# A change to a kernel

A Trainium2 kernel in raw Bass. Each change is traced through the code before it is run; then its result is given, and at the end why.

## The inputs

From the reference program:

~~~python
D_MODEL = 1024
BATCH = 1
SEQ = 256
DEPTH = 2
MEM_LEN = 256
MIX_WIDTH = D_MODEL
SSM_WIDTH = D_MODEL // 4
SSM_GROUP = 16
SSM_GROUPS = SSM_WIDTH // SSM_GROUP
SSM_STATE = 64
SSM_DT_MIN = 1e-3
SSM_DT_MAX = 1e-1
RET_HEADS = 4
RET_HEAD_DIM = D_MODEL // 16
RET_WIDTH = RET_HEADS * RET_HEAD_DIM
RET_CHUNK = 128
ROPE_BASE = 10000.0
SB_HEADS = 8
SB_HEAD_DIM = D_MODEL // 16
SB_WIDTH = SB_HEADS * SB_HEAD_DIM
SB_BLOCK = 128
IN_COLS = SSM_WIDTH + 4 * RET_WIDTH + 3 * SB_WIDTH
CROSS_HEADS = 4
CROSS_HEAD_DIM = D_MODEL // CROSS_HEADS
D_FF = ((8 * D_MODEL // 3 + 255) // 256) * 256
N_EXPERTS = 8
TOP_K = 2
N_DENSE = (DEPTH + 1) // 2
N_MOE = DEPTH // 2
NORM_EPS = 1e-6
GN_EPS = 1e-6
kernel_name = "hybrid_s5_retention_stickbreak_moe"
F32 = jnp.float32
~~~

The reference program's inputs, by name, type and shape:

~~~text
x: float32 [1, 256, 1024]
mem: float32 [1, 256, 1024]
mix_norm_w: float32 [2, 1024]
w_in: float32 [2, 1024, 2816]
ssm_lambda_re: float32 [2, 16, 64]
ssm_lambda_im: float32 [2, 16, 64]
ssm_b_re: float32 [2, 16, 64, 16]
ssm_b_im: float32 [2, 16, 64, 16]
ssm_c_re: float32 [2, 16, 16, 64]
ssm_c_im: float32 [2, 16, 16, 64]
ssm_d: float32 [2, 256]
ssm_log_dt: float32 [2, 16]
ssm_w_glu: float32 [2, 256, 256]
mix_out_gain: float32 [2, 1024]
w_out: float32 [2, 1024, 1024]
cross_norm_w: float32 [2, 1024]
mem_norm_w: float32 [1024]
w_cross_q: float32 [2, 1024, 1024]
w_cross_kv: float32 [2, 1024, 2048]
w_cross_o: float32 [2, 1024, 1024]
ffn_norm_w: float32 [2, 1024]
w_dense_gu: float32 [1, 1024, 5632]
w_dense_down: float32 [1, 2816, 1024]
w_router: float32 [1, 1024, 8]
w_expert_gu: float32 [1, 8, 1024, 5632]
w_expert_down: float32 [1, 8, 2816, 1024]
final_norm_w: float32 [1024]
~~~

## The kernel

This version passes the check below. Parts that the changes do not touch are left out, as marked.

~~~python
import math
from contextlib import ExitStack
import numpy as np
import concourse.bass as bass
from concourse import mybir
F32 = mybir.dt.float32
F32R = mybir.dt.float32r
I32 = mybir.dt.int32
ACT = mybir.ActivationFunctionType
ALU = mybir.AluOpType
AX_X = mybir.AxisListType.X
P = 128
D = 1024
S = 256
DEPTH = 2
KC = D // P
TT = S // P
EPS = 1e-6
SSM_W = 256
NT = 8
RH = 4
SH = 8
DH = 64
CH = 4
F = 2816
NJ = F // 256
NE = 8
SLOTS = 11
JOBS_E = 6 * NJ
SLOT = 1024
STAGES = 3
ROUND = 128
MASKED = -30000.0
TWO_PI_HI = 6.28125
TWO_PI_LO = 2 * math.pi - 6.28125
ROUNDER = 12582912.0
CONST = {}
_at = 0
for _name, _w in (("ident", 128), ("tri_ge", 128), ("ones", 128), ("tri_lt", 128), ("iota", 128),
                  ("group_mask", 128), ("neg_mask", 384), ("mask_bias", 384), ("decay", RH * 256),
                  ("rope_cos", 128), ("rope_sin", 128), ("first_key", 8), ("half", 128)):
    CONST[_name] = (_at, _at + _w)
    _at += _w
CONST_W = _at
ROW = {}
# ... lines 46 to 56 left out
ROWS = _at
def constants():
    c = np.zeros((P, CONST_W), np.float32)
    def put(name, a):
        c[:, CONST[name][0]:CONST[name][1]] = a.reshape(P, -1)
# ... lines 62 to 66 left out
    put("iota", np.tile(p, (P, 1)))
# ... lines 68 to 81 left out
    put("first_key", np.tile(8.0 - np.arange(8), (P, 1)))
# ... lines 83 to 86 left out
    def full(name, l, cb):
        jobs.extend([(name, l, cb, kq) for kq in range(4)])
    def swiglu(name):
        out = []
        for step in range(NJ + 2):
            if step < NJ:
                out += [(name + "_gu", step, kq) for kq in range(4)]
            if step >= 2:
                out += [(name + "_down", step - 2, k) for k in range(2)]
        return out
# ... lines 97 to 108 left out
def plan_banks():
    uses, count = {}, [0] * 8
    def use(bank, *key):
        uses[key] = (bank, count[bank])
        count[bank] += 1
    turn = [0]
    def rot(*key, among=range(8)):
        use(among[turn[0] % len(among)], *key)
        turn[0] += 1
# ... lines 118 to 149 left out
        turn[0] = 0
# ... lines 151 to 193 left out
    before = list(count)
    def expert(r):
        use(6, "xg", r, 0)
        use(7, "xg", r, 1)
        for step in range(NJ):
            use(2 + step % 2, "egu", r, step)
            use(4 + step % 2, "ehT", r, step)
        for n in range(2):
            use(n, "ey", r, n)
        for i in range(4):
            use((0, 1, 4, 5)[i], "eo", r, i)
    expert(0)
    per_expert = [count[b] - before[b] for b in range(8)]
    for b in range(8):
        count[b] = before[b] + NE * per_expert[b]
    turn[0] = 0
    for i in range(4):
        rot("scT", 1, i)
    expert(1)
    return uses, per_expert
def swiglu_order(engine, expert):
    _, blocks = plan_jobs()
    no = {k[0][7:] + str(k[1:]): n for n, k in enumerate(blocks)}
    items = [(float(i), "block", i) for i in range(JOBS_E)]
    for j in range(NJ):
        gu = no["gu" + str((j, 3))] + STAGES
        turn = no["down" + str((j - 1, 1))] if 1 <= j < NJ - 1 or (j == NJ - 1 and not expert) else \
            no["gu" + str((1, 3))] if j == 0 else no["down" + str((NJ - 3, 1))]
        turned = turn + STAGES
        if engine == "scalar":
            items.append((gu - 0.5, "silu", j))
            items.append((turned - (1.3 if j == NJ - 2 else 0.4), "hidden", j))
        else:
            items.append((gu + 0.5, "gated", j))
            items.append((turned - 0.3 if j == NJ - 2 else turned + 0.5, "hidden", j))
    return items
def expert_order(engine):
    items = swiglu_order(engine, True)
    if engine == "scalar":
        items += [(20.5, "scatter_matrix", 0), (-0.6, "gathered", 0)]
        items += [(JOBS_E + 1.5, "result", 0), (JOBS_E + 1.6, "result", 1)]
    else:
        items += [(-1.4, "tokens", 0), (-0.5, "tokens_rest", 0)]
        items += [(JOBS_E + 5.6 + 0.1 * (i % 2) + i // 2, "scattered", i) for i in range(4)]
    return items
SCALAR_DENSE, VECTOR_DENSE = swiglu_order("scalar", False), swiglu_order("vector", False)
SCALAR_EXPERT, VECTOR_EXPERT = expert_order("scalar"), expert_order("vector")
def schedule(items):
    return sorted(items, key=lambda x: x[0])
N_ROW_LOADS = 8 * DEPTH + 2
N_SSM_LOADS = 7
IN_COLS = {"u": 0, "rqk": 256, "rvg": 768, "sq": 1280, "sk": 1792, "sv": 2304}
def trunk(nc, a, out):
    jobs, expert_jobs = plan_jobs()
    job_no = {k: n for n, k in enumerate(jobs)}
    ejob_no = {k: n for n, k in enumerate(expert_jobs)}
    BASE = len(jobs)
    uses, per_expert = plan_banks()
    with ExitStack() as ctx:
        def sb(name, *shape, dt=F32):
            return ctx.enter_context(nc.sbuf_tensor(name, [P, *shape], dt))
        def sem(name):
            return ctx.enter_context(nc.semaphore(name))
        ps = ctx.enter_context(nc.psum_tensor("ps", [P, 8, 512], F32))
        split_at = -(-nc.sbuf_base // 32) * 32
        zone_b = sb("zone_b", NT, 2, S)
        ring = sb("ring", SLOTS, SLOT)
        w_hi = sb("w_hi", STAGES, SLOT, dt=F32R)
        w_lo = sb("w_lo", STAGES, SLOT, dt=F32R)
        h_hi = sb("h_hi", 2, 2, S, dt=F32R)
        h_lo = sb("h_lo", 2, 2, S, dt=F32R)
        x_hi = nc.alloc_sbuf_tensor_at("x_hi", [P, KC, S], F32R, offset=split_at)
        x_lo = nc.alloc_sbuf_tensor_at("x_lo", [P, KC, S], F32R, offset=split_at + 4 * KC * S)
        h = sb("h", TT, D)
        hs = sb("hs", TT, D)
        xT = sb("xT", KC, S)
        yT = sb("yT", KC, S)
        memT = sb("memT", KC, S)
        ckv = sb("ckv", 2, 2048)
        consts = sb("consts", CONST_W)
        rows_in = sb("rows_in", P)
        ldt = sb("ldt", DEPTH, NT)
        cols = sb("cols", P + DEPTH * NT)
        braw = sb("braw", 2, NT, 16)
        craw = sb("craw", 2, 2, 2, 64)
        wglu = sb("wglu", 2, 256)
        wrt = sb("wrt", KC, NE)
        sp = sb("sp", 20, DEPTH * NT)
        stat = sb("stat", 64)
        flag = sb("flag", 1, dt=I32)
        rot_tab = sb("rot_tab", 2, NT, S)
        zone_s = sb("zone_s", 6144)
        ptmp = sb("ptmp", 2, S)
        eps = sb("eps", 1)
        cstat = sb("cstat", 4)
        def c(name):
            return consts[:, CONST[name][0]:CONST[name][1]]
        ident, ones = c("ident"), c("ones")
        def col(name, l, i):
            r = ROW[name, l] + i
            return cols[:, r:r + 1]
        kT = ckv[:, 0, :].rearrange("p (c s) -> p c s", c=KC)
        vr = ckv[:, 1, :].rearrange("p (t d) -> p t d", t=TT)
        rqkT = ckv[:, 0, 0:1024].rearrange("p (c s) -> p c s", c=4)
        rvg = ckv[:, 0, 1024:2048].rearrange("p (t d) -> p t d", t=TT)
        rsc = ckv[:, 1, 0:768].rearrange("p (b s) -> p b s", b=2)
        ro = ckv[:, 1, 768:1280].rearrange("p (t d) -> p t d", t=TT)
        ro2 = ckv[:, 1, 1280:1792].rearrange("p (t d) -> p t d", t=TT)
        rqk = yT[:, 4:8, :].rearrange("p (t q) s -> p t (q s)", t=TT)
        rtmp = yT[:, 0:2, :].rearrange("p (x q) s -> p x (q s)", x=2)
        sqT = zone_s[:, 0:1024].rearrange("p (c s) -> p c s", c=4)
        skT = zone_s[:, 1024:2048].rearrange("p (c s) -> p c s", c=4)
        sv = zone_s[:, 2048:3072].rearrange("p (t d) -> p t d", t=TT)
        sa = zone_s[:, 3072:3840].rearrange("p (b s) -> p b s", b=2)
        slf = xT[:, 0:3, :].rearrange("p c s -> p (c s)").rearrange("p (b s) -> p b s", b=2)
        sw = xT[:, 3:6, :].rearrange("p c s -> p (c s)").rearrange("p (b s) -> p b s", b=2)
        uT = zone_s[:, 3840:4352].rearrange("p (c s) -> p c s", c=2)
        bb = zone_s[:, 4352:4864].rearrange("p (r i x) -> p r i x", r=2, i=NT)
        BT = zone_s[:, 4864:5376].rearrange("p (f r s) -> p f r s", f=2, r=2)
        CT = zone_s[:, 5376:5888].rearrange("p (f r s) -> p f r s", f=2, r=2)
        bbt = zone_s[:, 5888:6144].rearrange("p (r i x) -> p r i x", r=2, i=NT)
        yin = hs[:, 0, :].rearrange("p (r i s) -> p r i s", r=2, i=2)
        ysc = hs[:, 1, :].rearrange("p (r i s) -> p r i s", r=2, i=2)
        vtmp = yT[:, 2:4, :]
        rot_tmp = ckv[:, 1, :].rearrange("p (x i s) -> p x i s", x=2, i=NT)
        gT = zone_b[:, 0]
        glu_s = zone_b[:, 1]
        sq_a = zone_b[:, 2]
        sq_c = zone_b[:, 4:6].rearrange("p i r s -> p (i r) s")
        rstd_a = zone_b[:, 3, 0]
        rstd_c = zone_b[:, 3, 1]
        cqT = zone_b[:, 0:4].rearrange("p i r s -> p (i r) s")
        cp = zone_b[:, 4:6].rearrange("p i r s -> p i r s")
        cpT = zone_b[:, 6:8]
        sg = zone_s[:, 0:512].rearrange("p (b s) -> p b s", b=2)
        hh = zone_s[:, 512:1536].rearrange("p (b t s) -> p b t s", b=2, t=2)
        sel = rot_tab[:, 0].rearrange("p i s -> p (i s)")
        gsel = zone_b[:, 0:4].rearrange("p i r s -> p (i r s)")
        scT = rot_tab[:, 1].rearrange("p i s -> p (i s)")
        xg = zone_s[:, 2560:3584].rearrange("p (c s) -> p c s", c=KC)
        ye = zone_s[:, 3584:4608]
        sc_cur = zone_s[:, 4608:4864]
        rt = zone_s[:, 4864:5888].rearrange("p (n x) -> p n x", n=64)
        fin_w = yT[:, 0:4, :].rearrange("p c s -> p (c s)")
        sqj = yT[:, 4:8, :].rearrange("p c s -> p (c s)")
        landed = [sem(f"slot{s}_landed") for s in range(SLOTS)]
        bank_filled = [sem(f"bank{b}_filled") for b in range(8)]
        bank_free = [sem(f"bank{b}_free") for b in range(8)]
        consts_in, x_in, mem_in, rows_landed, ssm_in, router_in, finw_in, out_done = (
            sem(n) for n in ("consts_in", "x_in", "mem_in", "rows_landed", "ssm_in", "router_in", "finw_in", "out_done"))
        dve_step, act_step, pool_step = sem("dve_step"), sem("act_step"), sem("pool_step")
        names = ("eps_ready rstd_ready hs_ready sp_dt sp_range sp_sin sp_ready bb_ready rot_ready yin_im ysc_ready "
                 "x_re x_im rqk_ready rgn_sq rgn_rstd yb_ready sa_ready slf_ready sw_ready gelu_ready glu_ready sqa_ready "
                 "sqc_ready rstda rstdc ya_T yc_T cs_max cp_exp cp_ready gate_exp gate_in sel_ready gsel_ready mask_ready "
                 "flag_ready sg_ready sc_ready h_final final_ready ring_read hi_ready lo_ready stage_read xT_hi xT_lo hT_hi hT_lo xg_raw").split()
        s = {n: sem(n) for n in names}
        def bank(key):
            return ps[:, uses[key][0], :]
        def wait_filled(eng, *key, e=None):
            b, n = uses[key]
            eng.wait_ge(bank_filled[b], n + 1 if e is None else e * per_expert[b] + (n + 1))
        def wait_taken(eng, *key, e=None):
            b, n = uses[key]
            eng.wait_ge(bank_free[b], n + 1 if e is None else e * per_expert[b] + (n + 1))
        def free(ins, *key):
            ins.then_inc(bank_free[uses[key][0]], 1)
        class Chain:
            def __init__(self, eng, sem_, base=0):
                self.eng, self.sem, self.n = eng, sem_, base
            def do(self, ins):
                ins.then_inc(self.sem, 1)
                self.n += 1
                self.settle()
            def settle(self):
                self.eng.wait_ge(self.sem, self.n)
# ... lines 369 to 387 left out
        def dense_no(k):
            return job_no[k] - job_no["dense_gu", 0, 0]
        def stage_release(blocks, fill_gu, fill_down):
            out, n = [], 0
            for k in blocks:
                if k[0].endswith("_gu") and k[2] == 3:
                    out.append(fill_gu(k[1]))
                elif k[0].endswith("_down") and k[1:] == (NJ - 1, 1):
                    out.append(fill_down)
                else:
                    n += 1
                    out.append(n)
            return out, n
# ... lines 401 to 421 left out
        def slot_of(n):
            return ring[:, n % SLOTS, :]
        def start_load(sp_, n, src):
            dst = slot_of(n)
            if len(src.shape) == 4:
                dst = dst.rearrange("p (k g f) -> p k g f", k=2, g=2)
                for g in range(2):
                    sp_.dma_start(dst[:, :, g, :], src[:, :, g, :]).then_inc(landed[n % SLOTS], 16)
            else:
                if len(src.shape) == 3:
                    dst = dst.rearrange("p (k n) -> p k n", k=src.shape[1])
                sp_.dma_start(dst, src).then_inc(landed[n % SLOTS], 16)
        def parts(key):
            return 2 if key[0].endswith("_gu") else 1
# ... lines 436 to 443 left out
        def stage_free(eng, what, e=None, r=0):
            if isinstance(what, int):
                eng.wait_ge(s["stage_read"], what if e is None else e * READS + (READS * (1 + NE * r) + what))
            else:
                wait_filled(eng, *what, e=e)
        def experts(eng, order, do):
            items = schedule(order)
            def body(e, first, last):
                mine = [(at, what, j, 0) for at, what, j in items if 0 <= at < JOBS_E]
                before = [(at - JOBS_E, what, j, -1) for at, what, j in items if at >= JOBS_E and not first]
                after = [(at + JOBS_E, what, j, 1) for at, what, j in items if at < 0 and not last]
                for _, what, j, d in sorted(mine + before + after, key=lambda x: x[0]):
                    do[what](e + d, j)
                if last:
                    for at, what, j in items:
                        if at >= JOBS_E:
                            do[what](e, j)
# ... lines 461 to 466 left out
        def _(sync):
# ... lines 468 to 473 left out
            def wait_free(k):
                if k in dense_jobs:
                    sync.wait_ge(s["lo_ready"], dense_no(k) + 1)
                elif isinstance(release[k], int):
                    sync.wait_ge(s["ring_read"], release[k])
                else:
                    wait_filled(sync, *release[k])
# ... lines 481 to 483 left out
            def expert_source(i, e):
                k = expert_jobs[i]
                one = isinstance(e, int)
                if k[0] == "expert_gu":
                    w = a["w_expert_gu"][0].rearrange("e (k p) (g f) -> p e k g f", p=P, g=2)
                    kk, f = slice(2 * k[2], 2 * k[2] + 2), slice(256 * k[1], 256 * k[1] + 256)
                    return w[:, e, kk, :, f] if one else w[:, bass.ds(e, 1), kk, :, f].rearrange("p e k g f -> p (e k) g f")
                w = a["w_expert_down"][0].rearrange("e (j k p) n -> p e j k n", p=P, k=2)
                return w[:, e, k[1], k[2]] if one else w[:, bass.ds(e, 1), k[1], k[2]]
            def expert_round(r):
                def split(e, i):
                    sync.wait_ge(s["lo_ready"], e * JOBS_E + (JOBS_E * (1 + NE * r) + i + 1))
                for i in range(SLOTS):
                    if r == 0:
# ... lines 498 to 520 left out
        def _(pe):
            seen = [0] * 8
            def claim(*key, e=None, again=False):
                b, n = uses[key]
                if e is None:
                    assert seen[b] == n, key
                    seen[b] += 1
                    if n:
                        pe.wait_ge(bank_free[b], n)
                else:
                    pe.wait_ge(bank_free[b], e * per_expert[b] + n)
                return ps[:, b, :]
            def done(mm, *key):
                mm.then_inc(bank_filled[uses[key][0]], 1)
            def arrived(key):
                n = job_no[key]
                pe.wait_ge(landed[n % SLOTS], landed_at[n])
                return slot_of(n)
            def split_block(n, i):
                pe.wait_ge(s["lo_ready"], n + 1)
                return w_hi[:, i % STAGES, :], w_lo[:, i % STAGES, :]
            def product3(dst, x, x_rest, w, w_rest, first, last):
                nc.tensor.matmul(dst, x, w, start=first, stop=False, skip_group_check=True)
                nc.tensor.matmul(dst, x_rest, w, start=False, stop=False, skip_group_check=True)
                return nc.tensor.matmul(dst, x, w_rest, start=False, stop=last, skip_group_check=True)
            def transposes_of_rows(l, which, src):
                for i in range(4):
                    bk = claim("normT", l, which, i)
                    for cc in range(2):
                        for t in range(TT):
                            o = cc * 256 + t * P
                            ch = 2 * i + cc
                            mm = nc.tensor.transpose(bk[:, o:o + P], src[:, t, ch * P:(ch + 1) * P], ident)
                    done(mm, "normT", l, which, i)
            def rows_product(keys, lhs, name, l, cb, kc=KC):
                banks = [claim(*k) for k in keys]
                for kq in range(4):
# ... lines 558 to 567 left out
            def cols_product(keys, rhs, name, l, cb):
                ws = [arrived((name, l, cb, kq)).rearrange("p (k n) -> p k n", k=2) for kq in range(4)]
                for i, key in enumerate(keys):
                    bk = claim(*key)
                    for cc in range(2):
                        m = (2 * i + cc) * P
                        for kk in range(KC):
                            mm = nc.tensor.matmul(bk[:, cc * 256:cc * 256 + 256], ws[kk // 2][:, kk % 2, m:m + P],
                                                  rhs[:, kk, :], start=(kk == 0), stop=(kk == KC - 1))
                    done(mm, *key)
            def all_taken(*keys):
                for k in keys:
                    wait_taken(pe, *k)
            def xT_written(l, which):
                all_taken(*[("normT", l, which, i) for i in range(4)])
# ... lines 583 to 591 left out
            for l in range(DEPTH):
# ... lines 593 to 639 left out
                def ret_scores(hd):
                    bk = claim("rs", l, hd)
                    p0, cc = DH * (hd % 2), hd // 2
                    nc.tensor.matmul(bk[:, 0:256], rqkT[p0:p0 + DH, 2 + cc, 0:P], rqkT[p0:p0 + DH, cc, :], start=True, stop=True)
                    mm = nc.tensor.matmul(bk[:, 256:384], rqkT[p0:p0 + DH, 2 + cc, P:256], rqkT[p0:p0 + DH, cc, P:256],
                                          start=True, stop=True)
                    done(mm, "rs", l, hd)
                def ret_out(hd):
                    wait_taken(pe, "rs", l, hd)
                    sc, o = rsc[:, hd % 2], DH * hd
                    nc.tensor.matmul(ob[:, o:o + DH], sc[:, 0:P], rvg[:, 0, o:o + DH], start=True, stop=True)
                    nc.tensor.matmul(ob[:, 256 + o:256 + o + DH], sc[:, P:256], rvg[:, 0, o:o + DH], start=True, stop=False)
                    return nc.tensor.matmul(ob[:, 256 + o:256 + o + DH], sc[:, 256:384], rvg[:, 1, o:o + DH],
                                            start=False, stop=True)
# ... lines 654 to 741 left out
                def cross_scores(hd):
                    bk = claim("cs", l, hd)
                    for t in range(TT):
                        for k in range(2):
                            mm = nc.tensor.matmul(bk[:, 256 * t:256 * t + 256], cqT[:, 2 * hd + k, t * P:(t + 1) * P],
                                                  kT[:, 2 * hd + k, :], start=(k == 0), stop=(k == 1))
                    done(mm, "cs", l, hd)
# ... lines 749 to 775 left out
                if l == 0:
                    pe.wait_ge(s["xT_hi"], 1)
                    pe.wait_ge(s["xT_lo"], 1)
                    for step in range(NJ + 2):
                        if step < NJ:
# ... lines 781 to 811 left out
                        if 1 <= step <= NJ:
                            j = step - 1
                            for t in range(TT):
                                wait_taken(pe, "gu", j, t)
                                bk = claim("hT", j, t)
                                for k in range(2):
# ... lines 818 to 835 left out
            def expert_round(r):
# ... lines 837 to 846 left out
                def gather(e):
                    for i in range(2):
                        bk = claim("xg", r, i, e=e)
                        for x in range(4):
                            ch = 4 * i + x
                            for t in range(TT):
                                mm = nc.tensor.matmul(bk[:, x * P:(x + 1) * P], hs[:, t, ch * P:(ch + 1) * P],
                                                      sel[:, bass.ds(e * 256 + t * P, P)], start=(t == 0), stop=(t == 1))
                        done(mm, "xg", r, i)
                def gate_up(e, step):
                    bk = claim("egu", r, step, e=e)
                    for kq in range(4):
                        i = ejob_no["expert_gu", step, kq]
                        w, w_rest = (x.rearrange("p (k n) -> p k n", k=2) for x in split_block(e * JOBS_E + (first + i), i))
                        for k in range(2):
                            kk = 2 * kq + k
                            mm = product3(bk, x_hi[:, kk, 0:P], x_lo[:, kk, 0:P], w[:, k, :], w_rest[:, k, :],
                                          kk == 0, kk == KC - 1)
                        if kq < 3:
                            mm.then_inc(s["stage_read"], 1)
                    done(mm, "egu", r, step)
                def down(e, j):
                    for k in range(2):
# ... lines 870 to 881 left out
                        if (j, k) != (NJ - 1, 1):
                            mm.then_inc(s["stage_read"], 1)
                def turn(e, j):
                    wait_taken(pe, "egu", r, j, e=e)
                    bk = claim("ehT", r, j, e=e)
                    for k in range(2):
                        mm = nc.tensor.transpose(bk[:, k * P:(k + 1) * P], hh[:, j % 2, 0, k * P:(k + 1) * P], ident)
                    done(mm, "ehT", r, j)
                def scatter(e):
                    for n in range(2):
                        wait_taken(pe, "ey", r, n, e=e)
                    pe.wait_ge(s["sc_ready"], e + (1 + r * NE))
                    for i in range(4):
                        t, n = i // 2, i % 2
                        bk = claim("eo", r, i, e=e)
                        mm = nc.tensor.matmul(bk, sc_cur[:, t * P:(t + 1) * P], ye[:, 512 * n:512 * n + 512],
                                              start=True, stop=True)
                        done(mm, "eo", r, i)
                def gathered(e):
                    pe.wait_ge(s["xT_hi"], e + (2 + r * NE))
                    pe.wait_ge(s["xT_lo"], e + (2 + r * NE))
                def expert(e, last):
                    for step in range(1, NJ):
# ... lines 905 to 931 left out
        def _(act):
# ... lines 933 to 946 left out
            def load_ssm(l):
                for r, n in enumerate(("ssm_b_re", "ssm_b_im")):
                    act.dma_start(braw[:, r], a[n][l].rearrange("(i g) n x -> (g n) i x", g=2)).then_inc(ssm_in, 16)
                for r, n in enumerate(("ssm_c_re", "ssm_c_im")):
                    w = a[n][l].rearrange("(f g) x n -> (g x) f n", f=2)
                    for dup in range(2):
                        act.dma_start(craw[:, :, r, dup, :], w).then_inc(ssm_in, 16)
                act.dma_start(wglu[:, :, :], a["ssm_w_glu"][l].rearrange("(k p) n -> p k n", p=P)).then_inc(ssm_in, 16)
# ... lines 955 to 957 left out
            def row_norm(src, after=None, l=None):
# ... lines 959 to 972 left out
                ch.settle()
                nc.scalar.activation(stat[:, o:o + 2], stat[:, o + 2:o + 4], ACT.Exp, scale=-0.5).then_inc(s["rstd_ready"], 1)
            act.wait_ge(s["eps_ready"], 1)
            act.wait_ge(mem_in, 32)
            row_norm(memT.rearrange("p (t c) s -> p t (c s)", t=TT))
            wait_taken(act, "cols")
            nc.scalar.activation(sp[:, 1, :], cols[:, P:P + DEPTH * NT], ACT.Exp).then_inc(s["sp_dt"], 1)
            act.wait_ge(x_in, 16)
            row_norm(h)
# ... lines 982 to 987 left out
            for l in range(DEPTH):
                if l:
                    row_norm(h, "down")
                def evacuate(key, dst, scale=None):
                    wait_filled(act, *key)
                    if scale is None:
                        free(nc.scalar.copy(dst, bank(key)), *key)
                    else:
                        free(nc.scalar.mul(dst, bank(key), scale), *key)
                def two(dst, i):
                    return dst[:, 2 * i:2 * i + 2, :].rearrange("p c s -> p (c s)")
                evacuate(("u", l), uT.rearrange("p c s -> p (c s)"))
                for i in range(NT):
                    evacuate(("bu", l, i), zone_b[:, i].rearrange("p r s -> p (r s)"))
                for name, dst, sc in (("sq", sqT, DH ** -0.5), ("sk", skT, None)):
                    for i in range(2):
                        evacuate((name, l, i), two(dst, i), sc)
                for t in range(TT):
                    wait_filled(act, "rvg", l, t)
                    ch.do(nc.scalar.copy(rvg[:, t, 0:256], bank(("rvg", l, t))[:, 0:256]))
                    ch.settle()
                    free(nc.scalar.activation(rvg[:, t, 256:512], bank(("rvg", l, t))[:, 256:512], ACT.Silu), "rvg", l, t)
                for t in range(TT):
                    evacuate(("sv", l, t), sv[:, t, :])
                for w_ in range(2):
                    evacuate(("rT", l, w_), two(rqkT, w_))
                act.wait_ge(s["rgn_sq"], l + 1)
                ch.do(nc.scalar.activation(stat[:, 40:48], stat[:, 32:40], ACT.Ln, bias=eps[:, 0:1], scale=1.0 / DH))
                ch.settle()
                nc.scalar.activation(stat[:, 48:56], stat[:, 40:48], ACT.Exp, scale=-0.5).then_inc(s["rgn_rstd"], 1)
                for step in range(SH + 1):
                    if step < SH:
# ... lines 1020 to 1063 left out
                for hd in range(CH):
# ... lines 1065 to 1070 left out
                    ch.settle()
                    nc.scalar.copy(stat[:, 63:64], stat[:, 61:62]).then_inc(s["cp_exp"], 1)
                    evacuate(("cp", l, hd), cpT[:, hd % 2].rearrange("p m s -> p (m s)"))
                row_norm(h, "o", l)
                if l == 0:
# ... lines 1076 to 1078 left out
                    def silu(j):
                        for t in range(TT):
                            wait_filled(act, "gu", j, t)
                            nc.scalar.activation(sg[:, t], bank(("gu", j, t))[:, 0:256], ACT.Silu).then_inc(s["sg_ready"], 1)
                    def hidden(j):
                        for t in range(TT):
                            wait_filled(act, "hT", j, t)
                            nc.scalar.copy(h_hi[:, j % 2, :, t * P:(t + 1) * P],
                                           bank(("hT", j, t))[:, 0:256].rearrange("p (k s) -> p k s", k=2)).then_inc(s["hT_hi"], 1)
                    def hi_block(i):
                        n = job_no[dense_jobs[i]]
                        act.wait_ge(landed[n % SLOTS], landed_at[n])
                        if i >= STAGES:
                            stage_free(act, dense_stage[i - STAGES])
                        nc.scalar.copy(w_hi[:, i % STAGES, :], slot_of(n)).then_inc(s["hi_ready"], 1)
                    for _, what, j in schedule(SCALAR_DENSE):
                        {"block": hi_block, "silu": silu, "hidden": hidden}[what](j)
            act.wait_ge(s["gate_in"], 1)
            nc.scalar.activation(rt[:, 2, 0:2], rt[:, 1, 0:2], ACT.Exp).then_inc(s["gate_exp"], 1)
            def expert_round(r):
# ... lines 1099 to 1104 left out
                def silu(e, j):
                    wait_filled(act, "egu", r, j, e=e)
                    nc.scalar.activation(sg[:, j % 2], bank(("egu", r, j))[:, 0:256], ACT.Silu).then_inc(s["sg_ready"], 1)
                def hidden(e, j):
                    wait_filled(act, "ehT", r, j, e=e)
                    nc.scalar.copy(h_hi[:, j % 2, :, 0:P],
                                   bank(("ehT", r, j))[:, 0:256].rearrange("p (k s) -> p k s", k=2)).then_inc(s["hT_hi"], 1)
                def hi_block(e, i):
                    sl = (BASE + i) % SLOTS
                    act.wait_ge(landed[sl], e * e_total[sl] + (e_landed[i] + r * NE * e_total[sl]))
                    stage_free(act, stage[(i - STAGES) % JOBS_E], e if i >= STAGES else e - 1, r)
                    nc.scalar.copy(w_hi[:, i % STAGES, :], slot_of(BASE + i)).then_inc(s["hi_ready"], 1)
                def scatter_matrix(e, _):
                    b, n = uses["eo", r, 3]
                    act.wait_ge(bank_filled[b], e * per_expert[b] + (n + 1 - per_expert[b]))
                    nc.scalar.copy(sc_cur, scT[:, bass.ds(e * 256, 256)]).then_inc(s["sc_ready"], 1)
                def result(e, n_):
                    wait_filled(act, "ey", r, n_, e=e)
                    free(nc.scalar.copy(ye[:, 512 * n_:512 * n_ + 512], bank(("ey", r, n_))), "ey", r, n_)
                def gathered(e, _):
                    act.wait_ge(s["xg_raw"], e * 2 + (2 + 2 * NE * r))
                    nc.scalar.copy(x_hi[:, :, 0:P], xg).then_inc(s["xT_hi"], 1)
                do = {"block": hi_block, "silu": silu, "hidden": hidden, "scatter_matrix": scatter_matrix,
                      "result": result, "gathered": gathered}
# ... lines 1129 to 1133 left out
            with act.If(more):
                expert_round(1)
            act.dma_start(fin_w, a["final_norm_w"].rearrange("(o d) -> o d", o=1).to_broadcast([P, D])).then_inc(finw_in, 16)
            act.wait_ge(s["h_final"], 1)
            row_norm(h)
        @block.vector
        def _(dve):
            ch = Chain(dve, dve_step)
            v = nc.vector
            def tt(out_, x, y, op):
                ch.do(v.tensor_tensor(out_, x, y, op))
# ... lines 1145 to 1147 left out
            def scale_rows(src):
                n = norm_no[0]
                norm_no[0] += 1
                dve.wait_ge(s["rstd_ready"], n + 1)
                for t in range(TT):
                    ins = v.tensor_scalar(hs[:, t, :], src[:, t, :], stat[:, 4 * n + t:4 * n + t + 1], None, ALU.mult)
                    if t == TT - 1:
                        ins.then_inc(s["hs_ready"], 1)
                    else:
                        ch.do(ins)
                ch.settle()
            def scaled_transposes(l, which, dst, weight, wl):
                for i in range(4):
                    wait_filled(dve, "normT", l, which, i)
                    w = cols[:, ROW[weight, wl] + 2 * i:ROW[weight, wl] + 2 * i + 2]
                    free(v.tensor_tensor(dst[:, 2 * i:2 * i + 2, :], bank(("normT", l, which, i)).rearrange("p (c s) -> p c s", c=2),
                                         w.rearrange("p (c o) -> p c o", o=1).to_broadcast([P, 2, 256]), ALU.mult), "normT", l, which, i)
# ... lines 1165 to 1172 left out
            def spv(i):
                return sp[:, i, :].rearrange("p (l i) -> p l i", l=2)
# ... lines 1175 to 1215 left out
            def add_to_h(keys):
                for key, t, n in keys:
                    wait_filled(dve, *key)
                    hv = h[:, t, 512 * n:512 * n + 512]
                    free(v.tensor_tensor(hv, hv, bank(key), ALU.add), *key)
                for key, t, n in keys:
                    wait_taken(dve, *key)
            for l in range(DEPTH):
# ... lines 1224 to 1258 left out
                free(v.scalar_tensor_tensor(out=CT[:, :, 1, :], in0=cb4[:, :, 1, :], scalar=-1.0, in1=gm, op0=ALU.mult, op1=ALU.mult), "CT", l)
                dve.wait_ge(s["rot_ready"], l + 1)
                for g in range(4):
                    wait_taken(dve, "bu", l, 2 * g)
# ... lines 1263 to 1301 left out
                def wide(x):
                    return x.rearrange("p (g o) -> p g o", o=1).to_broadcast([P, 8, DH])
# ... lines 1304 to 1351 left out
                ch.settle()
                v.tensor_copy(stat[:, 60:61], stat[:, 62:63]).then_inc(s["ya_T"], 1)
                dve.wait_ge(s["rstdc"], l + 1)
                for cc in range(4):
                    ch.do(v.scalar_tensor_tensor(out=yT[:, 4 + cc, :], in0=yT[:, 4 + cc, :], scalar=col("gain", l, 4 + cc), in1=rstd_c,
                                                 op0=ALU.mult, op1=ALU.mult))
                ch.settle()
                v.tensor_copy(stat[:, 60:61], stat[:, 62:63]).then_inc(s["yc_T"], 1)
                add_to_h([(("out", l, n, t), t, n) for n in range(2) for t in range(TT)])
                scale_rows(h)
                scaled_transposes(l, "cross", xT, "cross_norm", l)
                def head_out(hd):
                    wait_filled(dve, "co", l, hd)
                    free(v.tensor_copy(yT[:, 2 * hd:2 * hd + 2, :].rearrange("p c s -> p (c s)"), bank(("co", l, hd))), "co", l, hd)
                for hd in range(CH):
                    wait_filled(dve, "cs", l, hd)
                    ch.do(v.tensor_reduce(cstat[:, 0:2], bank(("cs", l, hd)).rearrange("p (t s) -> p t s", t=2), AX_X, ALU.max))
                    ch.settle()
                    v.tensor_scalar(stat[:, 56:58], cstat[:, 0:2], -1.0, None, ALU.mult).then_inc(s["cs_max"], 1)
                    dve.wait_ge(s["cp_exp"], CH * l + hd + 1)
                    free(v.reciprocal(cstat[:, 2:4], stat[:, 58:60]), "cs", l, hd)
# ... lines 1373 to 1386 left out
                if l == 0:
                    dve.wait_ge(s["xT_hi"], 1)
                    v.tensor_tensor(x_lo[:, :, :], xT[:, :, :], x_hi[:, :, :].bitcast(F32), ALU.subtract).then_inc(s["xT_lo"], 1)
                    def gated(j):
                        for t in range(TT):
                            dve.wait_ge(s["sg_ready"], 2 * j + t + 1)
                            if j >= 2:
                                wait_filled(dve, "hT", j - 2, t)
                            free(v.tensor_tensor(hh[:, j % 2, t, :], sg[:, t], bank(("gu", j, t))[:, 256:512], ALU.mult), "gu", j, t)
                    def hidden(j):
                        for t in range(TT):
                            dve.wait_ge(s["hT_hi"], 2 * j + t + 1)
                            ts = slice(t * P, (t + 1) * P)
                            v.tensor_tensor(h_lo[:, j % 2, :, ts], bank(("hT", j, t))[:, 0:256].rearrange("p (k s) -> p k s", k=2),
                                            h_hi[:, j % 2, :, ts].bitcast(F32), ALU.subtract).then_inc(s["hT_lo"], 1)
                            dve.wait_ge(s["hT_lo"], 2 * j + t + 1)
                            free(v.tensor_copy(stat[:, 60:61], stat[:, 62:63]), "hT", j, t)
                    def lo_block(i):
                        dve.wait_ge(s["hi_ready"], i + 1)
                        v.tensor_tensor(w_lo[:, i % STAGES, :], slot_of(job_no[dense_jobs[i]]), w_hi[:, i % STAGES, :].bitcast(F32),
                                        ALU.subtract).then_inc(s["lo_ready"], 1)
                    for _, what, j in schedule(VECTOR_DENSE):
                        {"block": lo_block, "gated": gated, "hidden": hidden}[what](j)
                    add_to_h([(("down", 2 * t + n), t, n) for t in range(TT) for n in range(2)])
            def r3(i):
                return rt[:, i, :].rearrange("p (t e) -> p t e", t=2)
            def over_e(x):
                return x.rearrange("p (t o) -> p t o", o=1).to_broadcast([P, 2, NE])
            MASK, DIFF, EXPD, LOG, EQ, KEY, OH1, OH2, GATE, SLOTN, MX, CNT = range(12)
            key8 = c("first_key").rearrange("p (o e) -> p o e", o=1).to_broadcast([P, 2, NE])
            wait_filled(dve, "logits")
            free(v.tensor_copy(rt[:, LOG, :], bank(("logits",))[:, 0:16]), "logits")
            wait_taken(dve, "logits")
            for k, oh in enumerate((OH1, OH2)):
# ... lines 1421 to 1456 left out
            def expert_round(r):
# ... lines 1458 to 1461 left out
                def spread(x):
                    return x.rearrange("p (t e o) -> p e t o", t=2, o=1).to_broadcast([P, NE, 2, P])
# ... lines 1464 to 1467 left out
                dve.wait_ge(s["sel_ready"], r + 1)
                v.tensor_tensor(gsel4, sel4, spread(rt[:, GATE, :]), ALU.mult).then_inc(s["gsel_ready"], 1)
                fw = cols[:, ROW["ffn_norm", 1]:ROW["ffn_norm", 1] + 8].rearrange("p (c o) -> p c o", o=1)
                def tokens(e, _):
                    for i in range(2):
                        wait_filled(dve, "xg", r, i, e=e)
                        v.tensor_tensor(xg[:, 4 * i:4 * i + 4, :], bank(("xg", r, i)).rearrange("p (c s) -> p c s", c=4),
                                        fw[:, 4 * i:4 * i + 4].to_broadcast([P, 4, P]), ALU.mult).then_inc(s["xg_raw"], 1)
                def tokens_rest(e, _):
                    dve.wait_ge(s["xT_hi"], e + (2 + NE * r))
                    for i in range(2):
                        dve.wait_ge(s["xg_raw"], e * 2 + (2 + 2 * NE * r))
                        free(v.tensor_copy(stat[:, 60 + i:61 + i], stat[:, 62:63]), "xg", r, i)
                    v.tensor_tensor(x_lo[:, :, 0:P], xg, x_hi[:, :, 0:P].bitcast(F32), ALU.subtract).then_inc(s["xT_lo"], 1)
                def gated(e, j):
                    dve.wait_ge(s["sg_ready"], e * NJ + (2 * NJ + j + 1 + r * NE * NJ))
                    if j >= 2:
                        wait_filled(dve, "ehT", r, j - 2, e=e)
                    free(v.tensor_tensor(hh[:, j % 2, 0, :], sg[:, j % 2], bank(("egu", r, j))[:, 256:512], ALU.mult), "egu", r, j)
                def hidden(e, j):
                    n = e * NJ + (2 * NJ + j + 1 + r * NE * NJ)
                    dve.wait_ge(s["hT_hi"], n)
                    v.tensor_tensor(h_lo[:, j % 2, :, 0:P], bank(("ehT", r, j))[:, 0:256].rearrange("p (k s) -> p k s", k=2),
                                    h_hi[:, j % 2, :, 0:P].bitcast(F32), ALU.subtract).then_inc(s["hT_lo"], 1)
                    dve.wait_ge(s["hT_lo"], n)
                    free(v.tensor_copy(stat[:, 60:61], stat[:, 62:63]), "ehT", r, j)
                def lo_block(e, i):
                    dve.wait_ge(s["hi_ready"], e * JOBS_E + (JOBS_E * (1 + NE * r) + i + 1))
                    v.tensor_tensor(w_lo[:, i % STAGES, :], slot_of(BASE + i), w_hi[:, i % STAGES, :].bitcast(F32),
                                    ALU.subtract).then_inc(s["lo_ready"], 1)
                def scattered(e, i):
                    wait_filled(dve, "eo", r, i, e=e)
                    hv = h[:, i // 2, 512 * (i % 2):512 * (i % 2) + 512]
                    free(v.tensor_tensor(hv, hv, bank(("eo", r, i)), ALU.add), "eo", r, i)
                do = {"block": lo_block, "gated": gated, "hidden": hidden, "tokens": tokens, "tokens_rest": tokens_rest,
                      "scattered": scattered}
# ... lines 1504 to 1509 left out
            with dve.If(more):
                expert_round(1)
            v.tensor_copy(stat[:, 60:61], stat[:, 62:63]).then_inc(s["h_final"], 1)
            n = norm_no[0]
            dve.wait_ge(s["rstd_ready"], n + 1)
# ... lines 1515 to 1519 left out
        def _(pool):
            ch = Chain(pool, pool_step)
            g_ = nc.gpsimd
            def tt(out_, x, y, op):
                ch.do(g_.tensor_tensor(out_, x, y, op))
            pool.wait_ge(s["sp_ready"], 1)
            for l in range(DEPTH):
                pool.wait_ge(ssm_in, 16 * N_SSM_LOADS * (l + 1))
                if l:
                    wait_filled(pool, "gu", 0, 0)
                ch.do(g_.memset(bb[:, :, :, :], 0.0))
                ch.settle()
                for q in range(2):
                    p0 = 64 * q
                    rows = slice(p0, p0 + 64)
                    def z(i):
                        return sp[rows, i, 8 * l:8 * l + 8].rearrange("p (i o) -> p i o", o=1).to_broadcast([64, NT, 16])
                    br, bi = braw[rows, 0], braw[rows, 1]
                    for r, (x, y, op) in enumerate(((br, bi, ALU.subtract), (bi, br, ALU.add))):
# ... lines 1539 to 1542 left out
                        if q and r:
                            ins.then_inc(s["bb_ready"], 1)
                        else:
                            ch.do(ins)
                            ch.settle()
                pool.wait_ge(s["bb_ready"], l + 1)
                re, im = rot_tab[:, 0], rot_tab[:, 1]
                ch.do(g_.memset(re[:, :, 0:1], 1.0))
                ch.do(g_.memset(im[:, :, 0:1], 0.0))
                ch.do(g_.tensor_copy(re[:, :, 1:2], sp[:, 12, 8 * l:8 * l + 8].rearrange("p (i o) -> p i o", o=1)))
                ch.do(g_.tensor_copy(im[:, :, 1:2], sp[:, 5, 8 * l:8 * l + 8].rearrange("p (i o) -> p i o", o=1)))
                ch.settle()
                m = 1
                while m < S:
                    n = min(m, S - 1 - m)
                    if n <= 0:
                        break
                    w_ = [P, NT, n]
                    lo, hi, top = slice(1, n + 1), slice(m + 1, m + n + 1), slice(m, m + 1)
                    t1 = rot_tmp[:, 0, :, 0:n]
                    t2 = rot_tmp[:, 1, :, 0:n]
                    mr, mi = re[:, :, top].to_broadcast(w_), im[:, :, top].to_broadcast(w_)
                    tt(t1, re[:, :, lo], mr, ALU.mult)
                    tt(t2, im[:, :, lo], mi, ALU.mult)
                    ch.settle()
                    tt(re[:, :, hi], t1, t2, ALU.subtract)
                    ch.settle()
                    tt(t1, re[:, :, lo], mi, ALU.mult)
                    tt(t2, im[:, :, lo], mr, ALU.mult)
                    ch.settle()
                    tt(im[:, :, hi], t1, t2, ALU.add)
                    ch.settle()
                    m *= 2
                g_.memset(ptmp[:, 0, 0:1], 0.0).then_inc(s["rot_ready"], 1)
                pool.wait_ge(s["rot_ready"], l + 1)
                for g in range(4):
                    wait_taken(pool, "bu", l, 2 * g)
# ... lines 1580 to 1596 left out
_INS = ["x", "mem", "mix_norm_w", "w_in", "ssm_lambda_re", "ssm_lambda_im", "ssm_b_re", "ssm_b_im", "ssm_c_re", "ssm_c_im",
        "ssm_d", "ssm_log_dt", "ssm_w_glu", "mix_out_gain", "w_out", "cross_norm_w", "mem_norm_w", "w_cross_q", "w_cross_kv",
        "w_cross_o", "ffn_norm_w", "w_dense_gu", "w_dense_down", "w_router", "w_expert_gu", "w_expert_down", "final_norm_w"]
def kernel(**inputs):
# ... lines 1601 to 1606 left out
    for name, v in host.items():
        arrays[f"in_{name}"] = v
        args[name] = nc.dram_tensor(f"in_{name}", v.shape, mybir.dt.from_np(v.dtype), kind="ExternalInput").ap()
    out = nc.dram_tensor("out_0", (1, S, D), F32, kind="ExternalOutput").ap()
# ... lines 1611 to 1614 left out
~~~

## The check

Each version is built for the chip and then run in the instruction-level simulator with its race detector on. The run must end, and the outputs must be finite and agree with the reference within bounds. A version can fail by a data race, a semaphore race, a deadlock, NaN or inf, wrong values, a read of memory that it has not written, or a refusal by the build. The simulator fills memory that was never written with NaN and refuses most reads of bytes that still belong to an earlier tile.

## Change 1, to the kernel above

~~~diff
--- before.py
+++ after.py
@@ -28,7 +28,8 @@
 SLOTS = 11
 JOBS_E = 6 * NJ
 SLOT = 1024
-STAGES = 3
+STAGES = 6
+LAG = 4
 ROUND = 128
 MASKED = -30000.0
 TWO_PI_HI = 6.28125
@@ -216,25 +217,25 @@
     no = {k[0][7:] + str(k[1:]): n for n, k in enumerate(blocks)}
     items = [(float(i), "block", i) for i in range(JOBS_E)]
     for j in range(NJ):
-        gu = no["gu" + str((j, 3))] + STAGES
+        gu = no["gu" + str((j, 3))] + LAG
         turn = no["down" + str((j - 1, 1))] if 1 <= j < NJ - 1 or (j == NJ - 1 and not expert) else \
             no["gu" + str((1, 3))] if j == 0 else no["down" + str((NJ - 3, 1))]
-        turned = turn + STAGES
+        turned = turn + LAG
         if engine == "scalar":
             items.append((gu - 0.5, "silu", j))
             items.append((turned - (1.3 if j == NJ - 2 else 0.4), "hidden", j))
         else:
             items.append((gu + 0.5, "gated", j))
-            items.append((turned - 0.3 if j == NJ - 2 else turned + 0.5, "hidden", j))
+            items.append((turned - 0.6 if j == NJ - 2 else turned + 0.5, "hidden", j))
     return items
 def expert_order(engine):
     items = swiglu_order(engine, True)
     if engine == "scalar":
         items += [(20.5, "scatter_matrix", 0), (-0.6, "gathered", 0)]
-        items += [(JOBS_E + 1.5, "result", 0), (JOBS_E + 1.6, "result", 1)]
+        items += [(JOBS_E + LAG - 1.5, "result", 0), (JOBS_E + LAG - 1.4, "result", 1)]
     else:
         items += [(-1.4, "tokens", 0), (-0.5, "tokens_rest", 0)]
-        items += [(JOBS_E + 5.6 + 0.1 * (i % 2) + i // 2, "scattered", i) for i in range(4)]
+        items += [(JOBS_E + LAG + 2.6 + 0.1 * (i % 2) + i // 2, "scattered", i) for i in range(4)]
     return items
 SCALAR_DENSE, VECTOR_DENSE = swiglu_order("scalar", False), swiglu_order("vector", False)
 SCALAR_EXPERT, VECTOR_EXPERT = expert_order("scalar"), expert_order("vector")
@@ -255,21 +256,27 @@
         def sem(name):
             return ctx.enter_context(nc.semaphore(name))
         ps = ctx.enter_context(nc.psum_tensor("ps", [P, 8, 512], F32))
-        split_at = -(-nc.sbuf_base // 32) * 32
+        def place():
+            return -(-nc.sbuf_base // 32) * 32
+        split_at = place()
         zone_b = sb("zone_b", NT, 2, S)
         ring = sb("ring", SLOTS, SLOT)
-        w_hi = sb("w_hi", STAGES, SLOT, dt=F32R)
-        w_lo = sb("w_lo", STAGES, SLOT, dt=F32R)
         h_hi = sb("h_hi", 2, 2, S, dt=F32R)
         h_lo = sb("h_lo", 2, 2, S, dt=F32R)
         x_hi = nc.alloc_sbuf_tensor_at("x_hi", [P, KC, S], F32R, offset=split_at)
         x_lo = nc.alloc_sbuf_tensor_at("x_lo", [P, KC, S], F32R, offset=split_at + 4 * KC * S)
         h = sb("h", TT, D)
         hs = sb("hs", TT, D)
+        yT_at = place()
+        yT = sb("yT", KC, S)
         xT = sb("xT", KC, S)
-        yT = sb("yT", KC, S)
+        sb("w_lo_end", STAGES * SLOT - 2 * KC * S)
         memT = sb("memT", KC, S)
+        ckv_at = place()
         ckv = sb("ckv", 2, 2048)
+        sb("w_hi_end", STAGES * SLOT - 2 * 2048)
+        w_hi = nc.alloc_sbuf_tensor_at("w_hi", [P, STAGES, SLOT], F32R, offset=ckv_at)
+        w_lo = nc.alloc_sbuf_tensor_at("w_lo", [P, STAGES, SLOT], F32R, offset=yT_at)
         consts = sb("consts", CONST_W)
         rows_in = sb("rows_in", P)
         ldt = sb("ldt", DEPTH, NT)
@@ -315,7 +322,7 @@
         yin = hs[:, 0, :].rearrange("p (r i s) -> p r i s", r=2, i=2)
         ysc = hs[:, 1, :].rearrange("p (r i s) -> p r i s", r=2, i=2)
         vtmp = yT[:, 2:4, :]
-        rot_tmp = ckv[:, 1, :].rearrange("p (x i s) -> p x i s", x=2, i=NT)
+        rot_tmps = [x.rearrange("p (x i s) -> p x i s", x=2, i=NT) for x in (ckv[:, 1, :], zone_s[:, 1536:3584])]
         gT = zone_b[:, 0]
         glu_s = zone_b[:, 1]
         sq_a = zone_b[:, 2]
@@ -334,8 +341,8 @@
         ye = zone_s[:, 3584:4608]
         sc_cur = zone_s[:, 4608:4864]
         rt = zone_s[:, 4864:5888].rearrange("p (n x) -> p n x", n=64)
-        fin_w = yT[:, 0:4, :].rearrange("p c s -> p (c s)")
-        sqj = yT[:, 4:8, :].rearrange("p c s -> p (c s)")
+        fin_w = zone_s[:, 1536:2560]
+        sqj = zone_s[:, 0:1024]
         landed = [sem(f"slot{s}_landed") for s in range(SLOTS)]
         bank_filled = [sem(f"bank{b}_filled") for b in range(8)]
         bank_free = [sem(f"bank{b}_free") for b in range(8)]
@@ -999,6 +1006,8 @@
                 evacuate(("u", l), uT.rearrange("p c s -> p (c s)"))
                 for i in range(NT):
                     evacuate(("bu", l, i), zone_b[:, i].rearrange("p r s -> p (r s)"))
+                if l:
+                    act.wait_ge(s["rot_ready"], l + 1)
                 for name, dst, sc in (("sq", sqT, DH ** -0.5), ("sk", skT, None)):
                     for i in range(2):
                         evacuate((name, l, i), two(dst, i), sc)
@@ -1405,6 +1414,7 @@
                         dve.wait_ge(s["hi_ready"], i + 1)
                         v.tensor_tensor(w_lo[:, i % STAGES, :], slot_of(job_no[dense_jobs[i]]), w_hi[:, i % STAGES, :].bitcast(F32),
                                         ALU.subtract).then_inc(s["lo_ready"], 1)
+                    dve.wait_ge(s["xT_lo"], 1)
                     for _, what, j in schedule(VECTOR_DENSE):
                         {"block": lo_block, "gated": gated, "hidden": hidden}[what](j)
                     add_to_h([(("down", 2 * t + n), t, n) for t in range(TT) for n in range(2)])
@@ -1559,8 +1569,8 @@
                         break
                     w_ = [P, NT, n]
                     lo, hi, top = slice(1, n + 1), slice(m + 1, m + n + 1), slice(m, m + 1)
-                    t1 = rot_tmp[:, 0, :, 0:n]
-                    t2 = rot_tmp[:, 1, :, 0:n]
+                    t1 = rot_tmps[l][:, 0, :, 0:n]
+                    t2 = rot_tmps[l][:, 1, :, 0:n]
                     mr, mi = re[:, :, top].to_broadcast(w_), im[:, :, top].to_broadcast(w_)
                     tt(t1, re[:, :, lo], mr, ALU.mult)
                     tt(t2, im[:, :, lo], mi, ALU.mult)
~~~

### Trace

1. Hunks in order.
- `STAGES` 3→6, new `LAG = 4`.
- `swiglu_order` and `expert_order`: offsets use `LAG`; the vector `hidden` of j = NJ−2 goes to `turned - 0.6`; `result` and `scattered` move one later.
- Allocation: `w_hi` aliases `ckv` plus `w_hi_end`; `w_lo` aliases `yT`, `xT`, `w_lo_end`.
- `rot_tmps`: layer 0 in `ckv[:, 1]`, layer 1 in `zone_s[1536:3584]`.
- `fin_w` → `zone_s[1536:2560]`, `sqj` → `zone_s[0:1024]`.
- ScalarE waits `rot_ready >= 2` before the `sq`/`sk` evacuation of layer 1.
- VectorE waits `xT_lo >= 1` before the dense schedule.
- GpSimd uses `rot_tmps[l]`.

2. Space. Removed: 2 × 3 × 1024 × 4 = 24,576 B per partition. Added: two pads of (6144 − 4096) × 4 = 8,192 B each. The total shrinks by 8,192 B. `yT` and `xT` are 8,192 B each, multiples of 32, so `w_lo` stages 0–1 are `yT`, 2–3 are `xT`, 4–5 the pad. `w_hi` stages 0–3 are `ckv`, 4–5 the pad. `memT` stays outside both. `JOBS_E` = 66 divides by 6, so `i % STAGES` carries over between experts.

3. Job numbers from `swiglu`: gu0 = 0–3, gu1 = 4–7, and for s ≥ 2 gu(s) = 6s−4..6s−1, down(s−2) = 6s, 6s+1. So gu10 = 56–59, down8 = 60–61, down9 = 62–63, down10 = 64–65.

4. Can the ScalarE dense order deadlock? Block i waits for TensorE to have consumed block i−6. `silu(j)` sits at gu(j,3)+3.5: silu0 6.5, silu1 10.5, silu2 14.5, silu10 62.5. Block 6 needs block 0 consumed, which needs only blocks ≤ 0. `hidden(0)` sits at 10.6; down0 (12, 13) needs it, and block 18 is the first to need down0. Middle trip j = 5: turn = down(4,1) = 37, `hidden(5)` at 40.6; down5 = 42, 43, first needed by block 48. Last trips: `hidden(9)` at 61+4−1.3 = 63.7, `hidden(10)` at 63+4−0.4 = 66.6; block 65 needs only block 59. Each ScalarE wait points at work whose inputs were issued earlier.

5. VectorE: `gated(j)` at gu(j,3)+4.5, so gated0 7.5, gated1 11.5, gated2 15.5, each after its `silu`. `hidden(0)` at 11.5 follows gated1 by stable sort. `hidden(1)` at 17.5 needs the turn after down(0,1) = 13, whose lo blocks are out. `hidden(9)` at 64.4 follows gated10 at 63.5. Lo blocks up to i+4 precede an item tied to block i, and their hi blocks need only block i−2 consumed. No cycle appears in the printed lines; TensorE's step order is left out.

6. Is `sg[:, t]` overwritten by `silu(j+1)` before `gated(j)` reads it? In the dense path silu1 at 10.5 waits `wait_filled(act, "gu", j, t)`, and bank reuse is in the left-out part of `plan_banks`. Block 10 waits on stage 4, which implies lo block 4, before gated0 at 7.5. But gu1 filled implies `lo_ready >= 8`, lo block 7, also issued before 7.5. With the old offset gated0 stood at 6.5, ahead of lo block 7, and `lo_ready` of block 7 covered it. The new offset loses that edge unless the claim supplies it.

7. The claim, tested: gu(1,t) filled implies gu(0,t) freed only if both share a bank. The dense path holds four `down` accumulators (`("down", 2*t+n)`), which leaves four banks for `gu` (two per step) and `hT` (two per step). That count allows gu(j,t) one bank per t, so `claim` of gu(1,t) would wait on the `free` attached to `gated(0)`. But gated0 at 7.5 needs only silu0 at 6.5 and lo blocks ≤ 7, which need block 1 consumed, so no cycle forms. The assignment is left out; the bank count supports closure. For experts, `sg[:, j % 2]` and bank `2 + step % 2` tie `silu(j+2)` to the `free` in `gated(j)` directly.

8. Expert boundary. `before` items land at `result` 2.5/2.6, `scattered` 6.6–7.7. In the expert order, turn for j = 10 is down(8,1) = 61: ScalarE `hidden(10)` at 64.6, VectorE at 65.5, both inside. Block 2 of expert e needs block 62 of e−1, which needs hidden9 (63.7, 64.4), issued earlier. Blocks 4 and 5 need down10 consumed, likewise fed. VectorE `scattered` at 6.6 follows lo block 6, which needs gu0 kq0 of expert e consumed; the old order had lo block 5 needing block 2, so TensorE already ran gu0 before `scatter`. `gated(0)` at 7.5 comes between `scattered` 1 and 2; `eo` i = 2, 3 use banks 4, 5, and ehT0 claims bank 4 after `scattered(2)` at 7.6, ahead of VectorE `hidden(0)` at 11.5. That holds.

9. `w_lo` over `yT` and `xT`. The first `lo_block` follows `dve.wait_ge(s["xT_lo"], 1)`, so VectorE's read of `xT` is complete, and it had waited `xT_hi >= 1` for ScalarE's read. TensorE's last read of `yT` (cross output) precedes the `add_to_h` that feeds this norm. ScalarE's squares formerly went to `yT[:, 4:8]` through `sqj`, which now lies in `zone_s`. Layer 1 rewrites `xT` and `yT` after `add_to_h` on `down`, which waits for the last matmul reading `w_lo`.

10. `w_hi` over `ckv`. `hi_block(0..3)` follows `row_norm(h, "o", l)`, hence the cross-attention reads of `kT`/`vr`. GpSimd used to write `ckv[:, 1]` for layer 1 once `("gu", 0, 0)` filled; that use has moved to `zone_s[1536:3584]`, which the dense phase (`sg`, `hh` in 0:1536) leaves alone. Layer 1's `skT` (1024:2048), `sv` and `sa` overlap it, and the new `rot_ready >= 2` wait precedes all three ScalarE writes. GpSimd needs only `ssm_in` and gu(0,0), so the wait is satisfiable. `xg` at 2560 comes far later.

11. First expert round: are `w_lo` stages 2–3 written while the router matmul reads `xT`? VectorE passes `wait_filled(dve, "logits")` first. ScalarE's first `hi_block` follows `gate_in`. Both aliases are free by then.

12. `sqj` at 0:1024 overlaps `sqT`, `sg`, `hh`. The "o" norm follows all stick-breaking reads; the "down" and final norms follow the accumulations that consumed `hh`. `fin_w` at 1536:2560 is touched by no expert buffer (`hh` ends at 1536, `xg` starts at 2560), and its earlier users `skT`/`sv` and GpSimd's `rot_tmps[1]` finished before the "out" product. The body of `row_norm` is left out.

13. Weighing: no certain fault follows from the printed lines. The riskiest alias is VectorE's `w_lo` write over `xT`, closed by `dve.wait_ge(s["xT_lo"], 1)`. The residual risks are the dense `sg` reuse of steps 6–7 and a deadlock in TensorE's unprinted order. The forecast is a pass.

Verdict before the run: it passes the check (chance of passing: 66 in 100).

### Result

The version failed with a data race.

~~~text
RaceCondition: Single-core race (core 0)
WRITE(stat) without proper synchronization with prior op WRITE(stat) which is DVE instruction #615, but this WRITE is only synchronized with DVE instructions through #614.
Prior Instruction I-12280 : DVE TensorCopy wait:S[hT_lo]>=33 out=[dt.float32@stat_set+60:[[64, 128], [1, 1]]] in=[dt.float32@stat_set+62:[[64, 128], [1, 1]]]  update:S[bank4_free]++1
Current Instruction I-12283 : DVE TensorCopy wait:S[xg_raw]>=4 out=[dt.float32@stat_set+60:[[64, 128], [1, 1]]] in=[dt.float32@stat_set+62:[[64, 128], [1, 1]]]  update:S[bank6_free]++1
~~~

## Trying a fix

Both instructions are VectorE copies into `stat[:, 60:61]`. I-12280, DVE #615, waits `hT_lo>=33` and frees bank 4: `hidden` of expert 0, j = 10. I-12283 waits `xg_raw>=4` and frees bank 6: `tokens_rest` of expert 1, covered only through #614. In the kernel before, that `hidden` stood at 61+3+0.5 = 64.5, ahead of `tokens` at 66-1.4 = 64.6, whose later `xg_raw` increments covered its copy. `turned = turn + LAG` moves it to 65.5, after `tokens` and tied with `tokens_rest` at 66-0.5; the stable sort keeps `mine` first, so the copies meet with an older `xg_raw` count between them. The repair must put `hidden` before `tokens` again. Its own entry is the place, since moving `tokens` would shift the next expert's inputs.

~~~diff
--- before.py
+++ after.py
@@ -227,5 +227,6 @@
         else:
             items.append((gu + 0.5, "gated", j))
-            items.append((turned - 0.6 if j == NJ - 2 else turned + 0.5, "hidden", j))
+            early = 0.6 if j == NJ - 2 else 0.5 if expert and j == NJ - 1 else -0.5
+            items.append((turned - early, "hidden", j))
     return items
 def expert_order(engine):
~~~

For experts, `hidden(9)`, `hidden(10)` and `tokens` now stand at 64.4, 64.5 and 64.6, so `xg_raw>=4` counts increments after the bank 4 copy. The dense order is unchanged. The new risk is a deadlock: VectorE waits before lo block 65 for ScalarE's `hidden(10)` at 64.6, which follows only hi block 64 and `gated(10)` at 63.5. The former kernel had VectorE at 64.5 too. Later experts and the final norm remain untried, so a pass is likely. Chance of passing: 83 in 100.

The patched version passed the check.

The run bears out the order and the absence of a deadlock in the simulator; the version was not run on a chip. The patch cures the fault with a wait that reaches the copy, giving up one block of lag for the expert `hidden(10)` on VectorE. "The repair must" is too strong: a completion wait between the copies would serve. "Follows only" is false: ScalarE's `hidden(10)` also follows `hidden(9)` and waits for the transpose. TensorE's expert order, which places that transpose, is in left-out lines, so the absence of a deadlock rests on the run and not on the printed code.

## Why change 1 failed

The rule comes from the message: two VectorE writes of the same bytes need a wait that reaches the earlier write, or an explicit drain between them. Before the change an increment attached to work issued after the first copy supplied it. Both copies move `stat[:, 62:63]` and no printed line reads column 60, so by the printed code only the checker objects (not run on a chip).

The trace in hindsight. Step 8 computed the deciding number and dropped it: "ScalarE `hidden(10)` at 64.6, VectorE at 65.5, both inside." It placed only the `before` items (`result`, `scattered`) and left out VectorE's `after` items, `tokens` and `tokens_rest`. It tested the new order for deadlock and bank reuse, not for the order of writes to scratch.

No step visited `stat`. Listing VectorE's tail from `expert_order` gives 64.4, 64.6, 65.0, 65.5, 65.5, with `hidden(10)` now past `tokens`.

Step 13's "no certain fault follows from the printed lines" is false. Step 5 is also wrong on a tie: `swiglu_order` appends `hidden(0)` before `gated(1)`, so at 11.5 the stable sort puts `hidden(0)` first, not after gated1; the kernel before the change has the same tie at 10.5, so this is not the fault. The dense `sg` suspicion of steps 6–7 is not the reported fault either; the patched version keeps that order and passes.

To carry over. When a change shifts the sort keys of one engine's schedule, write out the new order, including items wrapped in from the next trip. For each pair that shares bytes which at least one of them writes, scratch columns too, check for a wait that still reaches the earlier instruction, also where only the work that carries the counted increment has moved.
